# A change to a kernel

A Trainium2 kernel in raw Bass for eight cores. Each change is traced through the code before it is run; then its result is given, and at the end why.

## The inputs

From the reference program:

~~~python
D_MODEL = 1024
BATCH = 16
SEQ = 2048
DEPTH = 1
CHUNK = 64
CONV_CH = D_MODEL
CONV_WIDTH = 31
RET_HEADS = 4
RET_DK = D_MODEL // RET_HEADS
RET_DV = 2 * RET_DK
RET_QK = RET_HEADS * RET_DK
RET_V = RET_HEADS * RET_DV
FFN_HIDDEN = 2816
FFN_CONV_WIDTH = 3
PLE_DIM = 256
ROPE_BASE = 10000.0
LN_EPS = 1e-5
DEEPNORM_ALPHA = (2.0 * DEPTH) ** 0.25
DEEPNORM_BETA = (8.0 * DEPTH) ** -0.25
SPLIT_IDX = (
    CONV_CH,
    2 * CONV_CH,
    2 * CONV_CH + RET_QK,
    2 * CONV_CH + 2 * RET_QK,
    2 * CONV_CH + 2 * RET_QK + RET_V,
    2 * CONV_CH + 2 * RET_QK + 2 * RET_V,
    2 * CONV_CH + 2 * RET_QK + 2 * RET_V + D_MODEL,
)
IN_COLS = 2 * CONV_CH + 2 * RET_QK + 2 * RET_V + 2 * D_MODEL
def setup_inputs(seed: int = 0) -> dict:
    key = jax.random.key(seed)
    ks = jax.random.split(key, 32)
    f32 = jnp.float32
    L = DEPTH
    x = jax.random.normal(ks[0], (BATCH, SEQ, D_MODEL), f32)
    offsets = jax.random.randint(ks[1], (BATCH, 1), 0, 64) * CHUNK
    positions = (offsets + jnp.arange(SEQ, dtype=jnp.int32)[None, :]).astype(jnp.int32)
    p = jax.random.normal(ks[2], (DEPTH, BATCH, SEQ, PLE_DIM), f32)
    beta = DEEPNORM_BETA
    def gain(k, shape):
        return 1.0 + 0.05 * jax.random.normal(k, shape, f32)
    def small(k, shape):
        return 0.02 * jax.random.normal(k, shape, f32)
    return {
        'x': x,
        'positions': positions,
        'p': p,
        'ln0_g': gain(ks[3], (D_MODEL,)),
        'ln0_b': small(ks[4], (D_MODEL,)),
        'w_in': jax.random.normal(ks[5], (L, D_MODEL, IN_COLS), f32) * D_MODEL ** -0.5,
        'b_gate': small(ks[6], (L, 2, D_MODEL)),
        'conv_dw_w': jax.random.normal(ks[7], (L, CONV_WIDTH, CONV_CH), f32) * CONV_WIDTH ** -0.5,
        'conv_dw_b': small(ks[8], (L, CONV_CH)),
        'conv_ln_g': gain(ks[9], (L, CONV_CH)),
        'conv_ln_b': small(ks[10], (L, CONV_CH)),
        'w_conv_o': _xavier(ks[11], (L, CONV_CH, D_MODEL), beta),
        'b_conv_o': small(ks[12], (L, D_MODEL)),
        'ret_gn_g': gain(ks[13], (L, RET_HEADS, RET_DV)),
        'w_ret_o': _xavier(ks[14], (L, RET_V, D_MODEL), beta),
        'w_out': _xavier(ks[15], (L, D_MODEL, D_MODEL), beta),
        'ln1_g': gain(ks[16], (L, D_MODEL)),
        'ln1_b': small(ks[17], (L, D_MODEL)),
        'w_ffn_up': _xavier(ks[18], (L, D_MODEL, 2 * FFN_HIDDEN), beta),
        'ffn_dw_w': jax.random.normal(ks[19], (L, FFN_CONV_WIDTH, 2 * FFN_HIDDEN), f32) * FFN_CONV_WIDTH ** -0.5,
        'ffn_dw_b': small(ks[20], (L, 2 * FFN_HIDDEN)),
        'w_ffn_down': _xavier(ks[21], (L, FFN_HIDDEN, D_MODEL), beta),
        'w_ple': _xavier(ks[22], (L, PLE_DIM, D_MODEL), beta),
        'w_ple_gate': jax.random.normal(ks[23], (L, D_MODEL, D_MODEL), f32) * D_MODEL ** -0.5,
        'b_ple_gate': small(ks[24], (L, D_MODEL)),
        'ln2_g': gain(ks[25], (L, D_MODEL)),
        'ln2_b': small(ks[26], (L, D_MODEL)),
    }
~~~

## The kernel

This version passes the check below. Parts that the changes do not touch are left out, as marked.

~~~python
import contextlib
import numpy as np
import concourse.bass as bass
import concourse.mybir as mybir
from concourse.bass_utils import run_bass_kernel_spmd
F32 = mybir.dt.float32
BF16 = mybir.dt.bfloat16
I32 = mybir.dt.int32
AF = mybir.ActivationFunctionType
ALU = mybir.AluOpType
NCORES = 8
D = 1024
SEQ = 2048
TB = 512
NBLK = 8
TOK = 4096
H = 4
# ... lines 18 to 20 left out
NSLOT = 6
# ... lines 22 to 40 left out
NW = len(WALL)
# ... lines 42 to 46 left out
    for i, key in enumerate(WALL):
# ... lines 48 to 116 left out
    P = np.zeros((128, NP), np.float32)
# ... lines 118 to 140 left out
class Ring:
# ... lines 142 to 147 left out
    def take(self, key):
        assert key not in self.at, key
        self.at[key] = (self.count % self.n, self.count // self.n)
        self.count += 1
    def slot(self, key):
# ... lines 153 to 156 left out
    def freed(self, key):
        s, turn = self.at[key]
        return self.frees[s], turn + 1
# ... lines 160 to 164 left out
    def full_sem(self, key):
        return self.fulls[self.at[key][0]]
    def free_sem(self, key):
        return self.frees[self.at[key][0]]
def build_nc(nblk=NBLK):
# ... lines 170 to 179 left out
    wb_d = nc.dram_tensor("weights_bf", [NW, 128, 2048], BF16).ap()
# ... lines 181 to 184 left out
    with contextlib.ExitStack() as st:
# ... lines 186 to 189 left out
        def sem(name):
            return st.enter_context(nc.semaphore(name))
# ... lines 192 to 196 left out
        ONB = sb("ONB", [128, 128], BF16)
# ... lines 198 to 200 left out
        SF = sb("SF", [128, H, 2, 512], F32)
        WR = sb("WR", [128, NSLOT, 2048], BF16)
        BB = sb("BB", [128, 8, TB], BF16)
        XFS = sb("XFS", [128, 10240], BF16)
        UM = sb("UM", [128, 8 * 544], BF16)
        UH = sb("UH", [128, 8, 30], BF16)
        CS = sb("CS", [128, 2, TB], F32)
        RET = sb("RET", [128, 23296], BF16)
        Y32 = sb("Y32", [128, 8, TB], F32)
        FR = sb("FR", [128, 8, TB], F32)
# ... lines 211 to 222 left out
        U = UM[:].rearrange("p (f t) -> p f t", f=8)
# ... lines 224 to 237 left out
        A2 = FR[:].rearrange("p (s a) t -> p s a t", s=4)
        FRB = FR[:].rearrange("p a t -> p (a t)").bitcast(BF16)
        TH = T[:].rearrange("p t c -> p (t c)").bitcast(BF16)
        YBS = [FRB[:, 0:4096].rearrange("p (f t) -> p f t", f=8), TH[:, 0:4096].rearrange("p (f t) -> p f t", f=8)]
# ... lines 242 to 254 stand in the diff
        assert len(STAGE) == NW
# ... lines 256 to 261 stand in the diff
        COS = CS[:, 0, :]
        SIN = CS[:, 1, :]
        def pc(name, f=None, n=1):
            o, w = PCOLS[name]
            if f is None:
                return PAR[:, o:o + w]
            return PAR[:, o + f:o + f + n]
        def lnc(kind, tt, c, n=1):
            o = 128 + kind * 64 + tt * 16 + c
# ... lines 271 to 274 left out
        P = Ring(nc, st, "ps", 8)
        def bank(key):
            return PS[P.slot(key)]
        def bankb(key):
            return PS[P.slot(key)][:].bitcast(BF16)
        c_par, c_mk, c_id = sem("par_here"), sem("mask_here"), sem("ident_here")
        ones_made, cw_made, cw_kept = sem("ones_made"), sem("conv_weights_made"), sem("conv_weights_kept")
        negh_made, id4_made = sem("negh_made"), sem("id4_made")
        st_here = {r: sem("stage_here_" + r) for r in REGION}
        act_cast, dve_cast = sem("act_cast"), sem("dve_cast")
        w_kept = [sem("w_kept%d" % i) for i in range(NSLOT)]
        w_full = [sem("w_full%d" % i) for i in range(NSLOT)]
        dn_used = sem("dn_used")
        x0_here = [sem("x0_here%d" % i) for i in range(4)]
        x_here = [sem("x_here%d" % i) for i in range(4)]
        h_gone = [sem("h_gone%d" % i) for i in range(4)]
        r_here = [sem("res_here%d" % i) for i in range(4)]
        o_gone = [sem("o_gone%d" % i) for i in range(4)]
        pos_here, p_here = sem("pos_here"), sem("p_here")
        gv_here, bv_here = sem("gv_here"), sem("bv_here")
        l_var = [sem("ln%d_var" % i) for i in range(3)]
        l_rs = [sem("ln%d_rstd" % i) for i in range(3)]
        l_norm = [sem("ln%d_norm" % i) for i in range(3)]
        h_made, xb_made, xb1_made, h1_made, o_made = sem("h_made"), sem("xb_made"), sem("xb1_made"), sem("h1_made"), sem("o_made")
        b1_mul = sem("ln1_scaled")
        e_made, e_gone = sem("end_made"), sem("end_gone")
        r_arg, r_cs = sem("rope_arg"), sem("rope_cs")
        rot_m, qk_made = sem("rot_mul"), sem("qk_made")
        sb0_made, sb1_made = sem("state_start_bf"), sem("state_mid_bf")
        y_var, y_rs, rb_made = sem("y_var"), sem("y_rstd"), sem("rb_made")
# ... lines 305 to 310 stand in the diff
        f_corr, f_acc, f_conv, f_silu, f_hid = sem("ffn_halo"), sem("ffn_acc"), sem("ffn_conv"), sem("ffn_silu"), sem("ffn_hid")
        g_tanh, t_add = sem("pgate_tanh"), sem("ple_add")
        v_step, p_step = sem("dve_step"), sem("pool_step")
# ... lines 314 to 317 left out
        def nonfirst(b):
            return sum(1 for i in range(b) if not first(i))
        GSEQ, BSEQ = [("g0", 0)], [("b0", 0)]
        for b in range(nblk):
            if b > 0 and b + 1 < nblk:
# ... lines 323 to 334 left out
        wslot = []
        wturn = []
        wprev = []
        staged = []
# ... lines 339 to 344 left out
        def stage_user(i):
            return max((k for k in range(i) if STAGE[k] == STAGE[i]), default=None)
        def by_dve(k):
            return JOBS[k][0] == 0 and WALL[JOBS[k][1]][0] == "uv"
        def cast_done(k):
            n = sum(1 for j in range(k + 1) if by_dve(j) == by_dve(k))
            return (dve_cast if by_dve(k) else act_cast), n
        def written_back(k):
            return JOBS[k][0] == 1 or JOBS[k][1] not in LATER
# ... lines 354 to 360 left out
        def _(pe):
            def take(key):
                P.take(key)
                if P.turn(key):
                    pe.wait_ge(*P.before(key))
                return PS[P.slot(key)]
# ... lines 367 to 388 left out
            def pair(b, name, i, X, keys):
                W = chunk(b, (name, i), 8, keys[1])
                for q in range(2):
                    bk = take(keys[q])
                    mm8(bk[:], W, slice(q * 128, (q + 1) * 128), X).then_inc(P.full_sem(keys[q]), 1)
            def xt(b):
                for tt in range(4):
# ... lines 396 to 401 left out
                    ins.then_inc(P.full_sem(key), 1)
            def h1t(b, tt):
# ... lines 404 to 409 left out
                ins.then_inc(P.full_sem(key), 1)
            def conv_first(b):
                for tt in range(4):
                    pe.wait_ge(*P.freed(("xt", b, tt)))
# ... lines 414 to 428 left out
            def conv(b):
                for f in range(8):
                    key = ("dw", b, f)
# ... lines 432 to 434 left out
                    elif f % 2 == 0:
                        W = chunk(b, ("cw", f // 2), 64, ("dw", b, f + 1))
                    if f % 4 == 0:
                        if b == 0:
                            pe.wait_ge(ur0_here[f // 4], 256)
                        else:
                            pe.wait_ge(ur_here[f // 4], 256 * b)
                    bk = take(key)
                    for kq in range(8):
                        for g in range(4):
                            ins = pe.matmul(bk[32 * g:32 * g + 32, :], lhsT=W[:, (f % 2) * 32 + g * 8 + kq, :],
# ... lines 446 to 452 stand in the diff
                    bk = take(key)
                    for f in range(8):
                        ins = pe.matmul(bk[:], lhsT=ONB[:], rhs=X[:, f, :], start=f == 0, stop=f == 7)
                    ins.then_inc(P.full_sem(key), 1)
# ... lines 457 to 459 left out
            def head_vg(b, h, part):
                W = [chunk(b, ("vg"[part], h, kq), 4, ("vg", b, h, part, 3)) for kq in range(2)]
                for tt in range(4):
# ... lines 463 to 465 left out
                    bk = take(key)
                    for kt in range(8):
                        ins = pe.matmul(bk[:], lhsT=BB[:, kt, tt * 128:(tt + 1) * 128], rhs=W[kt // 4][:, kt % 4, :],
                                        start=kt == 0, stop=kt == 7)
                    ins.then_inc(P.full_sem(key), 1)
            def scores(b, h):
# ... lines 472 to 479 left out
                ins.then_inc(P.full_sem(key), 1)
                for c in range(2):
                    key = ("sc", b, h, c)
                    bk = take(key)
# ... lines 484 to 488 left out
                    ins.then_inc(P.full_sem(key), 1)
            def sums(b, h, c):
                n = 4 * b + h
                if c == 0:
                    pe.wait_ge(*P.freed(("kt", b, h)))
                    pe.wait_ge(*P.freed(("vg", b, h, 0, 3)))
                for d in range(0 if c == 1 and last(b) else 2):
                    key = ("pk", b, h, c, d)
                    bk = take(key)
# ... lines 498 to 500 left out
                    ins.then_inc(P.full_sem(key), 1)
                pe.wait_ge(*P.freed(("sc", b, h, c)))
# ... lines 503 to 505 left out
                elif inter:
                    pe.wait_ge(sb0_made, 2 * (4 * nonfirst(b) + h) + 2)
                for it in range(2):
                    tt = 2 * c + it
                    key = ("y", b, h, tt)
                    bk = take(key)
# ... lines 512 to 532 left out
            def gate_co(b, mp):
                Wg = chunk(b, ("ga", mp), 8, ("ga", b, 2 * mp + 1))
                Wc = chunk(b, ("co", mp), 8, ("co", b, 2 * mp + 1))
                for q in range(2):
                    m = 2 * mp + q
                    cols = slice(q * 128, (q + 1) * 128)
                    bk = take(("ga", b, m))
# ... lines 540 to 542 left out
                    bk = take(("co", b, m))
# ... lines 544 to 550 left out
            for b in range(nblk):
# ... lines 552 to 581 left out
                for m in range(8):
                    key = ("ro", b, m)
                    W = chunk(b, ("ro", m), 16, key)
                    bk = take(key)
                    for kt in range(16):
                        ins = pe.matmul(bk[:], lhsT=W[:, kt, :], rhs=RTT[:, kt, :], start=kt == 0, stop=kt == 15)
                    ins.then_inc(P.full_sem(key), 1)
# ... lines 589 to 591 left out
                for tt in range(4):
                    for half in range(2):
# ... lines 594 to 599 left out
                        bk = take(key)
# ... lines 601 to 603 left out
                        ins.then_inc(P.full_sem(key), 1)
# ... lines 605 to 609 left out
                for tt in range(4):
                    pe.wait_ge(*P.freed(("h1t", b, tt)))
                for jp in range(11):
                    Wu = [chunk(b, (("ug", "uv")[part], jp), 8, ("up", b, jp * 2 + 1, part)) for part in range(2)]
                    for q in range(2):
                        for part in range(2):
                            key = ("up", b, jp * 2 + q, part)
                            bk = take(key)
                            mm8(bk[:], Wu[part], slice(q * 128, (q + 1) * 128), BA).then_inc(P.full_sem(key), 1)
# ... lines 619 to 627 left out
                ins.then_inc(P.full_sem(key), 1)
                Wp = chunk(b, ("ple",), 2, ("pp", b, 1, 3))
                for half in range(2):
                    W = [chunk(b, ("pg", half, kq), 4, ("pg", b, half, 3)) for kq in range(2)]
                    for tt in range(4):
                        tok = slice(tt * 128, (tt + 1) * 128)
                        key = ("pg", b, half, tt)
                        bk = take(key)
                        for kt in range(8):
                            ins = pe.matmul(bk[:], lhsT=BA[:, kt, tok], rhs=W[kt // 4][:, kt % 4, :], start=kt == 0, stop=kt == 7)
                        ins.then_inc(P.full_sem(key), 1)
                        if half == 0 and tt == 0:
                            pe.wait_ge(*P.freed(("pt", b)))
                        key = ("pp", b, half, tt)
                        bk = take(key)
# ... lines 643 to 650 stand in the diff
                        W = {}
                        for tt in range(4):
                            for c in range(6):
                                if tt == 0:
                                    W[c] = chunk(b, ("dn", half, c), 4, keys[3])
                                    pe.wait_ge(f_hid, NJ * (b + 1))
                                if c == 0:
                                    bk = take(keys[tt])
                                for k in range(4 if c < 5 else 2):
                                    j = 4 * c + k
                                    ins = pe.matmul(bk[:], lhsT=HID[:, j, tt * 128:(tt + 1) * 128], rhs=W[c][:, k, :], start=j == 0, stop=j == NJ - 1)
                            ins.then_inc(P.full_sem(keys[tt]), 1)
                        break
                    for c in range(6):
# ... lines 665 to 667 left out
                        if c == 0:
                            bks = [take(k) for k in keys]
                        pe.wait_ge(f_hid, NJ * b + 4 * c + nj)
                        for tt in range(4):
# ... lines 672 to 674 left out
                            if c == 5:
                                ins.then_inc(P.full_sem(keys[tt]), 1)
# ... lines 677 to 682 left out
        def slot_free(eng, n):
            p = wprev[n]
            if p is None:
                return
            last = wlast[p]
            if last[0] is dn_used:
# ... lines 689 to 691 left out
            if p in staged and written_back(staged.index(p)):
                eng.wait_ge(*kept(staged.index(p)))
        @block.scalar
        def _(act):
            def cast(b, i):
                if (b, i) not in JOBS:
                    return
                k = JOBS.index((b, i))
                assert not by_dve(k)
# ... lines 701 to 706 stand in the diff
                               scale=lnc(kind, tt, 14)).then_inc(l_norm[kind], 1)
            def xt_out(b, tt):
                key = ("xt", b, tt)
# ... lines 710 to 717 left out
            def conv_gate(b, f):
                key = ("cg", b, f)
                act.wait_ge(*P.full(key))
                if f >= 4:
                    act.wait_ge(*P.freed(("cv", b, f - 4)))
# ... lines 723 to 725 left out
            def conv_out(b, f):
# ... lines 727 to 730 left out
                act.activation(out=Y32[:, f, :], in_=bank(key)[:], func=AF.Identity, bias=pc("cdb", f)).then_inc(c_y, 1)
# ... lines 732 to 734 left out
                act.activation(out=SQS[b == 0][:, f, :], in_=bank(key)[:], func=AF.Square, bias=pc("cdb", f)).then_inc(P.free_sem(key), 1)
# ... lines 736 to 740 left out
            def conv_silu(b):
                act.preload_act_table_set("sqrt_and_others")
                act.wait_ge(*P.freed(("e", b)))
                act.activation(out=ST[:, 1, :], in_=ST[:, 1, :], func=AF.Sqrt, bias=pc("eps", 0)).then_inc(ln_sd, 1)
                act.preload_act_table_set("silu_and_others")
                for f in range(8):
                    act.wait_ge(c_norm, 8 * b + f + 1)
                    act.activation(out=BA[:, f, :], in_=Y32[:, f, :], func=AF.Silu, bias=pc("clb", f), scale=pc("clg", f)).then_inc(c_silu, 1)
# ... lines 749 to 754 left out
            def state_start(b, h):
# ... lines 756 to 761 left out
                for d in range(2):
                    act.wait_ge(*P.freed(("pk", b - 1, h, 1, d)))
                    act.activation(out=SBF[:, 0, d, :], in_=SF[:, h, d, :], func=AF.Copy).then_inc(sb0_made, 1)
# ... lines 765 to 833 left out
            for b in range(nblk):
# ... lines 835 to 915 left out
                if not first(b):
                    act.wait_ge(f_corr, nonfirst(b) + 1)
# ... lines 918 to 940 left out
                if b == 0:
                    act.wait_ge(*cast_done(79))
                if b + 1 < nblk:
# ... lines 944 to 949 left out
                act.activation(out=PT[:], in_=bankb(key).rearrange("p (k t) -> p k t", k=2), func=AF.Copy).then_inc(P.free_sem(key), 1)
                cast(b, 81)
                cast(b, 82)
# ... lines 953 to 959 stand in the diff
                    if i == 7:
                        for k in range(84, 89):
                            cast(b, k)
                if b + 1 < nblk:
# ... lines 964 to 966 left out
        def _(dve):
            done = [0]
            def step(ins):
                ins.then_inc(v_step, 1)
                done[0] += 1
            def settle():
                dve.wait_ge(v_step, done[0])
            def tt2(out, in0, in1, op):
                return dve.tensor_tensor(out=out, in0=in0, in1=in1, op=op)
            def stt(out, in0, scalar, in1, op0, op1):
                return dve.scalar_tensor_tensor(out=out, in0=in0, scalar=scalar, in1=in1, op0=op0, op1=op1)
            def stats(kind, b, tt):
# ... lines 979 to 981 left out
                dve.bn_aggr(out=lnc(kind, tt, 12, 2), in_=lnc(kind, tt, 0, 12)).then_inc(l_var[kind], 1)
# ... lines 983 to 988 left out
            def x0_gain(tt):
                dve.wait_ge(*gv_at("g0", 0))
                dve.wait_ge(l_var[0], tt + 1)
                step(stt(T[:, tt, :], T[:, tt, :], lnc(0, tt, 12), GV[:], ALU.subtract, ALU.mult))
            def x0_cast(tt):
                settle()
                dve.wait_ge(*bv_at("b0", 0))
                dve.wait_ge(l_rs[0], tt + 1)
                stt(XB[:, tt, :], T[:, tt, :], lnc(0, tt, 14), BV[:], ALU.mult, ALU.add).then_inc(xb_made, 1)
            def x_cast(b, tt):
                dve.wait_ge(*h_at(b, tt))
                dve.tensor_copy(out=XB[:, tt, :], in_=T[:, tt, :]).then_inc(xb_made, 1)
            def u_halo(b):
                dve.memset(U[:, :, 542:544], 0.0)
                if first(b):
                    dve.memset(U[:, :, 0:30], 0.0).then_inc(halo_u, 1)
                else:
                    settle()
                    dve.tensor_copy(out=U[:, :, 0:30], in_=UH[:]).then_inc(halo_u, 1)
            def conv_val(b, f):
                key = ("cv", b, f)
                dve.wait_ge(*P.full(key))
                dve.wait_ge(*P.freed(("cg", b, f)))
                stt(U[:, f, 30:542], FC[:, f % 4, :], 1.0, bank(key)[:], ALU.add, ALU.mult).then_inc(P.free_sem(key), 1)
            def u_keep(b):
                if b + 1 < nblk and not first(b + 1):
                    dve.wait_ge(*P.freed(("cv", b, 7)))
                    step(dve.tensor_copy(out=UH[:], in_=U[:, :, 512:542]))
            def cast(i):
                assert by_dve(i)
                dve.wait_ge(*stage_full(i))
                slot_free(dve, staged[i])
                dve.tensor_copy(out=WR[:, wslot[staged[i]], :], in_=stage_of(i)).then_inc(dve_cast, 1)
            def conv_yb(b, f):
                if b == 0 and f == 0:
                    for tt in range(4):
                        dve.wait_ge(h_gone[tt], 16)
                dve.wait_ge(c_y, 8 * b + f + 1)
                dve.tensor_copy(out=YBS[b == 0][:, f, :], in_=Y32[:, f, :]).then_inc(yb_made, 1)
            def conv_var(b):
                ke, km = ("e", b), ("m", b)
                dve.wait_ge(*P.full(ke))
                dve.wait_ge(*P.freed(km))
                tt2(ST[:, 1, :], bank(ke)[:], ST[:, 1, :], ALU.subtract).then_inc(P.free_sem(ke), 1)
            def conv_norm(b):
                for f in range(8):
                    step(tt2(Y32[:, f, :], Y32[:, f, :], ST[:, 0, :], ALU.subtract))
# ... lines 1036 to 1039 left out
                for f in range(8):
                    tt2(Y32[:, f, :], Y32[:, f, :], ST[:, 1, :], ALU.mult).then_inc(c_norm, 1)
            def rope_arg(b):
# ... lines 1043 to 1052 left out
                for which in range(2):
# ... lines 1054 to 1069 left out
                    stt(src, cs, float(2 * np.pi), src, ALU.mult, ALU.add).then_inc(r_arg, 1)
# ... lines 1071 to 1188 left out
            for b in range(nblk):
# ... lines 1190 to 1230 left out
                for m in range(8):
# ... lines 1232 to 1238 left out
                    stt(FC[:, 2 + m % 2, :], FR[:, m, :], 1.0, bank(key)[:], ALU.add, ALU.mult).then_inc(P.free_sem(key), 1)
                    dve.wait_ge(*P.freed(key))
                    tt2(MIX[:, m, :], FC[:, 2 + m % 2, :], Y32[:, m, :], ALU.add).then_inc(mix_made, 1)
# ... lines 1242 to 1274 left out
                else:
# ... lines 1276 to 1278 left out
                    settle()
                    step(tt2(CORR[:, :, :, 0], CORR[:, :, :, 0], CORR[:, :, :, 1], ALU.add))
                    settle()
                    tt2(CORR[:, :, :, 1], ZV[:, :, :, 1], FW[:, :, :, 0], ALU.mult).then_inc(f_corr, 1)
                    dve.wait_ge(f_corr, nonfirst(b) + 1)
                for j in range(NJ):
# ... lines 1285 to 1288 left out
                    for part in range(2):
                        dve.wait_ge(f_acc, 44 * b + 2 * j + part + 1)
                        step(stt(A[:, part, 1:512], bank(keys[part])[:, 0:511], w1[part], A[:, part, 1:512], ALU.mult, ALU.add))
                    for part in range(2):
                        settle()
                        stt(A[:, part, 2:512], bank(keys[part])[:, 0:510], w0[part], A[:, part, 2:512], ALU.mult, ALU.add).then_inc(P.free_sem(keys[part]), 1)
                    dve.wait_ge(*P.freed(keys[0]))
                    dve.wait_ge(*P.freed(keys[1]))
# ... lines 1297 to 1305 stand in the diff
                    dve.wait_ge(*P.full(key))
                    if i == 0:
                        dve.wait_ge(*gv_at("bpg", b))
                    if i >= 4:
                        dve.wait_ge(t_add, 8 * b + i - 3)
                    tt2(FC[:, i % 4, :], bank(key)[:], GV[:, half * 512:half * 512 + 512], ALU.add).then_inc(P.free_sem(key), 1)
                def ple(i):
# ... lines 1313 to 1317 left out
                    stt(FC[:, i % 4, :], FC[:, i % 4, :], 1.0, bank(key)[:], ALU.add, ALU.mult).then_inc(P.free_sem(key), 1)
                    dve.wait_ge(*P.freed(key))
                    dve.wait_ge(h1_made, 4 * b + tt + 1)
                    stt(T[:, tt, hs], FC[:, i % 4, :], float(0.5 / ALPHA), T[:, tt, hs], ALU.mult, ALU.add).then_inc(t_add, 1)
                for i in range(8):
# ... lines 1323 to 1329 stand in the diff
                    conv_norm(b + 1)
                    rope_arg(b + 1)
                dn_out(b, 0)
                if b + 1 < nblk:
                    dn_out(b, 1)
            b = nblk - 1
            for tt in range(4):
                dve.wait_ge(*P.freed(("dn", b, 0, tt)))
                step(dve.bn_stats(out=lnc(2, tt, 0, 6), in_=T[:, tt, 0:512]))
            dve.wait_ge(*gv_at("g2", b))
            dve.wait_ge(*bv_at("b2", b))
            for tt in range(4):
# ... lines 1342 to 1344 left out
                stt(T[:, tt, 512:1024], bank(key)[:], float(1.0 / ALPHA), T[:, tt, 512:1024], ALU.mult, ALU.add).then_inc(P.free_sem(key), 1)
                dve.wait_ge(*P.freed(key))
                step(dve.bn_stats(out=lnc(2, tt, 6, 6), in_=T[:, tt, 512:1024]))
# ... lines 1348 to 1353 left out
                for half in range(2):
                    hs = slice(half * 512, half * 512 + 512)
                    stt(T[:, tt, hs], T[:, tt, hs], lnc(2, tt, 14), BV[:, hs], ALU.mult, ALU.add).then_inc(e_made, 1)
        @block.gpsimd
        def _(pool):
            done = [0]
            def step(ins):
                ins.then_inc(p_step, 1)
                done[0] += 1
            def settle():
                pool.wait_ge(p_step, done[0])
            def tt2(out, in0, in1, op):
                return pool.tensor_tensor(out=out, in0=in0, in1=in1, op=op)
            def rstd(kind, b, tt):
                pool.wait_ge(l_var[kind], 4 * b + tt + 1)
# ... lines 1369 to 1374 left out
                pool.tensor_scalar(out=lnc(kind, tt, 15), in0=lnc(kind, tt, 12), scalar1=-1.0, scalar2=r, op0=ALU.mult,
                                   op1=ALU.mult).then_inc(l_rs[kind], 1)
            def y_rstd(b, h, c):
                n = 4 * b + h
                pool.wait_ge(y_var, 4 * n + 2 * c + 2)
                if n >= 2:
                    m = n - 2
                    pool.wait_ge(*P.freed(("y", m // 4, m % 4, 2 * c + 1)))
# ... lines 1383 to 1392 left out
            def rotated(b, h, which):
# ... lines 1394 to 1396 left out
                tt2(dst[:, 0, :], FC[:, 0, :], FC[:, 1, :], ALU.subtract).then_inc(qk_made, 1)
                pool.wait_ge(*P.freed(("qk", b, h, which, 0)))
                tt2(dst[:, 1, :], FC[:, 2, :], FC[:, 3, :], ALU.add).then_inc(qk_made, 1)
# ... lines 1400 to 1405 left out
            def rows(b, tt):
                r0 = b * TB + tt * 128
                return slice(r0, r0 + 128)
            def h_make(b, tt):
# ... lines 1410 to 1414 left out
                tt2(T[:, tt, :], T[:, tt, :], BV[:], ALU.add).then_inc(h_made, 1)
# ... lines 1416 to 1419 left out
            def out_make(b, tt):
# ... lines 1421 to 1423 left out
                step(tt2(T[:, tt, :], T[:, tt, :], GV[:], ALU.mult))
                settle()
                tt2(T[:, tt, :], T[:, tt, :], BV[:], ALU.add).then_inc(o_made, 1)
# ... lines 1427 to 1430 left out
            def x_load(b, tt):
                if b == 1:
                    pool.wait_ge(h_gone[tt], 16)
                    pool.wait_ge(xb_made, tt + 1)
                    pool.wait_ge(*cast_done(19 + tt // 2))
                else:
                    pool.wait_ge(o_gone[tt], 16 * (b - 1))
                pool.dma_start(out=T[:, tt, :], in_=x_d[rows(b, tt), :]).then_inc(x_here[tt], 16)
            def ga_plus(b, m):
# ... lines 1440 to 1445 stand in the diff
            pool.dma_start(out=IDB[:], in_=id_d).then_inc(c_id, 16)
            pool.memset(NEGH[:], -0.5).then_inc(negh_made, 1)
            load_g("g0")
# ... lines 1449 to 1454 left out
            for q in range(4):
                n = slice(64 * q, 64 * q + 64)
                tt2(CWB[:, n, :], ID4[:].unsqueeze(1).broadcast_to([128, 64, 32]),
                    pc("cdw", 64 * q, 64).unsqueeze(2).broadcast_to([128, 64, 32]), ALU.mult).then_inc(cw_made, 1)
            for tt in range(4):
                pool.wait_ge(xb_made, tt + 1)
                step(pool.tensor_scalar(out=T[:, tt, :], in0=T[:, tt, :], scalar1=lnc(0, tt, 14), scalar2=1.0, op0=ALU.mult, op1=ALU.mult))
                settle()
                tt2(T[:, tt, :], T[:, tt, :], BV[:], ALU.add).then_inc(h_made, 1)
                h_store(0, tt)
            pool.wait_ge(halo_u, 1)
            pool.wait_ge(*cast_done(6))
            for k in range(32):
                if k % 16 == 0:
                    pool.wait_ge(*P.freed(("cv", 0, 3 + 4 * (k // 16))))
                half, g, tap = k // 16, k // 4 % 4, k % 4
                pool.dma_start(out=UR[half][32 * tap:32 * tap + 32, :, g, :],
                               in_=U[32 * g:32 * g + 32, 4 * half:4 * half + 4, tap:tap + 540]).then_inc(ur0_here[half], 16)
            for b in range(nblk):
                nxt = b + 1 < nblk
# ... lines 1475 to 1525 left out
                if nxt:
# ... lines 1527 to 1537 left out
                load_g("bpg")
                load_b("b2")
                pool.wait_ge(c_norm, 8 * (b + 1))
                pool.dma_start(out=PL, in_=p_d[b * TB:(b + 1) * TB, :].rearrange("(t p) c -> p t c", p=128)).then_inc(p_here, 16)
# ... lines 1542 to 1547 stand in the diff
                rstd(2, nblk - 1, tt)
            for tt in range(4):
                pool.wait_ge(o_gone[tt], 16 * (nblk - 1))
        @block.sync
        def _(sp):
            def shift_copy(b, i):
                if i == 0:
                    sp.wait_ge(halo_u, b + 1)
                    if b == 1:
                        sp.wait_ge(*cast_done(57))
                        sp.wait_ge(*cast_done(56))
                    sp.wait_ge(*P.full(("h1t", b - 1, 3)))
                if i % 16 == 0:
                    sp.wait_ge(*P.freed(("cv", b, 3 + 4 * (i // 16))))
                half, g, tap = i // 16, i // 4 % 4, i % 4
                sp.dma_start(out=UR[half][32 * tap:32 * tap + 32, :, g, :],
                             in_=U[32 * g:32 * g + 32, 4 * half:4 * half + 4, tap:tap + 540]).then_inc(ur_here[half], 16)
            def stage_load(k):
                again, i = JOBS[k]
# ... lines 1567 to 1573 stand in the diff
                    sp.wait_ge(*P.full(("e", 0)))
                if k == NW:
                    sp.wait_ge(*P.full(("e", 1)))
                    sp.wait_ge(c_silu, 16)
                if k in (22, 23):
                    sp.wait_ge(c_silu, 8)
                if k == 36:
                    sp.wait_ge(*P.full(("dw", 0, 7)))
                if k in (46, 47) or (again and 44 <= i < 56):
                    sp.wait_ge(*P.freed(("rt", again, 3, 1)))
                if k in (58, 59):
                    sp.wait_ge(mix_made, 8)
                if again and 79 <= i < 80:
                    sp.wait_ge(*P.freed(("wo", 1, 3, 1)))
                if k == 80 or (again and i > 80):
                    for half in range(2):
                        sp.wait_ge(ur_here[half], 256 * (again + 1))
# ... lines 1591 to 1602 stand in the diff
                    if b + 1 < nblk:
                        sp.wait_ge(h_gone[tt], 16 * (b + 2))
                        sp.wait_ge(xb_made, 4 * (b + 1) + tt + 1)
                    else:
                        sp.wait_ge(o_gone[tt], 16 * b)
                    r0 = b * TB + tt * 128
                    sp.dma_start(out=T[:, tt, :], in_=hs_d[r0:r0 + 128, :]).then_inc(r_here[tt], 16)
# ... lines 1610 to 1615 left out
                sp.dma_start(out=T[:, tt, :], in_=x_d[tt * 128:(tt + 1) * 128, :]).then_inc(x0_here[tt], 16)
            for tt in range(4):
                sp.wait_ge(x0_here[tt], 16)
            for i in range(7):
# ... lines 1620 to 1628 stand in the diff
                if wturn[n] is not None and name not in seen:
                    seen.add(name)
                    first_read.add((b, name))
            for n, (b, name) in enumerate(wq):
                s = wslot[n]
                if name == ("ro", 3):
                    residual(b)
                if name[0] in ("ug", "uv") and name[1] >= 3 and b + 1 < nblk:
# ... lines 1637 to 1639 left out
                if name == ("ple",) and b + 1 < nblk:
                    pos_load(b + 1)
                if wturn[n] is None:
                    i = staged.index(n)
# ... lines 1644 to 1654 stand in the diff
                        sp.dma_start(out=cw_d.rearrange("n p c -> p n c"), in_=FRB.rearrange("p (n c) -> p n c", n=4)).then_inc(cw_kept, 16)
                    continue
                if n < staged[NW - 1]:
                    ahead = sum(1 for k in staged if k < n) + (2 if name[0] in ("cg", "cv") else 1)
# ... lines 1659 to 1667 stand in the diff
                else:
                    i = WIDX[name]
                    src = wb_d[i]
# ... lines 1671 to 1673 left out
                sp.dma_start(out=WR[:, s, 0:sz], in_=src[:, 0:sz]).then_inc(w_full[s], 16)
            for tt in range(4):
                for half in range(2):
                    r0 = (nblk - 1) * TB + tt * 128
                    hs = slice(half * 512, half * 512 + 512)
                    sp.wait_ge(e_made, 2 * tt + half + 1)
                    sp.dma_start(out=out_d[r0:r0 + 128, hs], in_=T[:, tt, hs]).then_inc(e_gone, 16)
# ... lines 1681 to 1685 left out
    P, mk = _pack_params(inp)
# ... lines 1687 to 1714 left out
~~~

## The check

Each version is built for the chip and then run in the instruction-level simulator with its race detector on. The run must end, and the outputs must be finite and agree with the reference within bounds. A version can fail by a data race, a semaphore race, a deadlock, NaN or inf, wrong values, a read of memory that it has not written, or a refusal by the build. The simulator fills memory that was never written with NaN and refuses most reads of bytes that still belong to an earlier tile.

## Change 1, to the kernel above

~~~diff
--- before.py
+++ after.py
@@ -242,13 +242,14 @@
         SQS = [FRB[:, 4096:8192].rearrange("p (f t) -> p f t", f=8), TH[:, 4096:8192].rearrange("p (f t) -> p f t", f=8)]
         REGION = {
             "t0": T[:, 0:2, :].rearrange("p t c -> p (t c)"), "t1": T[:, 2:4, :].rearrange("p t c -> p (t c)"),
+            "s2": SF[:, 0:2, :, :].rearrange("p h d e -> p (h d e)"),
             "s": SF[:, 2:4, :, :].rearrange("p h d e -> p (h d e)"),
             "r0": RET[:, 0:4096].bitcast(F32), "r1": RET[:, 4096:8192].bitcast(F32),
             "ra": RET[:, 11264:15360].bitcast(F32), "rb": RET[:, 15360:19456].bitcast(F32),
             "f0": FR[:, 0:4, :].rearrange("p a t -> p (a t)"), "f1": FR[:, 4:8, :].rearrange("p a t -> p (a t)"),
             "y0": Y32[:, 0:4, :].rearrange("p a t -> p (a t)"), "y1": Y32[:, 4:8, :].rearrange("p a t -> p (a t)"),
             "u": UM[:, 0:4096].bitcast(F32), "x": XFS[:, 0:4096].bitcast(F32)}
-        STAGE = ("s y0 y1 r0 r1 ra rb s y0 y1 r0 r1 s y0 f0 f1 r0 r1 s t0 t1 r1 y0 y1 f0 f1 s r1 y0 y1 f0 f1 "
+        STAGE = ("s y0 y1 r0 r1 ra rb s y0 y1 r0 r1 s y0 s2 u r0 r1 s t0 t1 r1 y0 y1 f0 f1 s r1 y0 y1 f0 f1 "
                  "y0 y1 f0 f1 u f0 f1 u f0 f1 u f0 f1 u ra rb u ra rb ra rb ra rb ra "
                  "rb ra y0 y1 y0 y1 y0 y1 y0 y1 y0 y1 y0 y1 y0 y1 y0 y1 y0 y1 y0 y1 "
                  "y0 y1 u ra rb x u ra rb x u ra rb x u ra rb").split()
@@ -256,6 +257,8 @@
         LATER = []
         JOBS = [(0, i) for i in range(NW)]
         assert len(STAGE) == len(JOBS)
+        YS, QS = FR[:, 0, :], FR[:, 1, :]
+        YSB, QSB = FRB[:, 2048:2560], FRB[:, 2560:3072]
         CWB = FRB.rearrange("p (n c) -> p n c", c=32)
         PL = ST[:, 0, :].bitcast(BF16).rearrange("p (t c) -> p t c", t=4)
         ZH = ZHT[:, :].rearrange("p (c t) -> p c t", c=44)
@@ -305,6 +308,7 @@
         cg_made, halo_u = sem("cg_tanh"), sem("halo_u")
         ur0_here = [sem("ur0_here%d" % i) for i in range(2)]
         ur_here = [sem("ur_here%d" % i) for i in range(2)]
+        ys_made, qs_made = sem("conv_y_sum"), sem("conv_square_sum")
         c_y, yb_made = sem("conv_y"), sem("conv_yb")
         ln_sd, ln_rs, c_norm, c_silu = sem("cln_sd"), sem("cln_rs"), sem("conv_norm"), sem("conv_silu")
         ta_made, tp_made, tb_made, mix_made = sem("ga_tanh"), sem("ga_plus"), sem("gb_tanh"), sem("mix_made")
@@ -446,7 +450,15 @@
                                             rhs=UR[f // 4][:, f % 4, g, 4 * kq:4 * kq + 512], start=kq == 0, stop=kq == 7)
                     ins.then_inc(P.full_sem(key), 1)
             def conv_stats(b):
-                pe.wait_ge(yb_made, 8 * (b + 1))
+                if b > 0:
+                    pe.wait_ge(ys_made, b)
+                    pe.wait_ge(qs_made, b)
+                    for kind, X in (("m", YSB), ("e", QSB)):
+                        key = (kind, b)
+                        bk = take(key)
+                        pe.matmul(bk[:], lhsT=ONB[:], rhs=X, start=True, stop=True).then_inc(P.full_sem(key), 1)
+                    return
+                pe.wait_ge(yb_made, 8)
                 pe.wait_ge(*P.freed(("dw", b, 7)))
                 for kind, X in (("m", YBS[b == 0]), ("e", SQS[b == 0])):
                     key = (kind, b)
@@ -643,8 +655,8 @@
                         for k in range(2):
                             ins = pe.matmul(bk[:], lhsT=PT[:, k, tok], rhs=Wp[:, k, half * 512:(half + 1) * 512], start=k == 0, stop=k == 1)
                         ins.then_inc(P.full_sem(key), 1)
-                    if half == 0 and b + 1 < nblk:
-                        conv_stats(b + 1)
+                        if half == 1 and tt == 1 and b + 1 < nblk:
+                            conv_stats(b + 1)
                 for half in range(2):
                     keys = [("dn", b, half, tt) for tt in range(4)]
                     if half == 1 and b == nblk - 1:
@@ -701,6 +713,15 @@
                 act.wait_ge(*stage_full(k))
                 slot_free(act, staged[k])
                 act.activation(out=WR[:, wslot[staged[k]], :], in_=stage_of(k), func=AF.Copy).then_inc(act_cast, 1)
+                if k > 0 and by_dve(k - 1):
+                    write_back(k - 1)
+                write_back(k)
+            def write_back(k):
+                if not written_back(k):
+                    return
+                slot = wslot[staged[k]]
+                act.wait_ge(*cast_done(k))
+                act.dma_start(out=wb_d[JOBS[k][1]], in_=WR[:, slot, :]).then_inc(w_kept[slot], 16)
             def normalise(kind, b, tt):
                 act.wait_ge(l_rs[kind], 4 * b + tt + 1)
                 act.activation(out=T[:, tt, :], in_=T[:, tt, :], func=AF.Identity, bias=lnc(kind, tt, 15),
@@ -953,7 +974,7 @@
                 for i in range(8):
                     act.wait_ge(*P.freed(("pg", b, i // 4, i % 4)))
                     act.activation(out=FC[:, i % 4, :], in_=FC[:, i % 4, :], func=AF.Tanh, scale=0.5).then_inc(g_tanh, 1)
-                    if i == 3 and b + 1 < nblk:
+                    if i == 5 and b + 1 < nblk:
                         conv_mean(b + 1)
                     if i == 3:
                         cast(b, 83)
@@ -1297,9 +1318,6 @@
                     tt2(A[:, :, 0:2], A[:, :, 0:2], CORR[:, :, j, :], ALU.add).then_inc(f_conv, 1)
                     if b == 0 and j % 2 == 1 and j < 16:
                         cast(62 + j)
-                if b + 1 < nblk:
-                    for f in range(8):
-                        conv_yb(b + 1, f)
                 def bias(i):
                     half, tt = i // 4, i % 4
                     key = ("pg", b, half, tt)
@@ -1323,7 +1341,7 @@
                     bias(i)
                     if i >= 1:
                         ple(i - 1)
-                    if i == 4 and b + 1 < nblk:
+                    if i == 6 and b + 1 < nblk:
                         conv_var(b + 1)
                 ple(7)
                 if b + 1 < nblk:
@@ -1440,6 +1458,27 @@
                 pool.wait_ge(*P.freed(("ga", b, m)))
                 pool.tensor_scalar(out=FC[:, m % 4, :], in0=FC[:, m % 4, :], scalar1=1.0, scalar2=1.0, op0=ALU.add,
                                    op1=ALU.mult).then_inc(tp_made, 1)
+            def conv_sums(b):
+                pool.wait_ge(c_y, 8 * b + 2)
+                step(tt2(YS, Y32[:, 0, :], Y32[:, 1, :], ALU.add))
+                pool.wait_ge(*P.freed(("dw", b, 0)))
+                pool.wait_ge(*P.freed(("dw", b, 1)))
+                step(tt2(QS, SQS[0][:, 0, :], SQS[0][:, 1, :], ALU.add))
+                for f in range(2, 8):
+                    pool.wait_ge(c_y, 8 * b + f + 1)
+                    pool.wait_ge(p_step, done[0] - 1)
+                    ins = tt2(YSB if f == 7 else YS, YS, Y32[:, f, :], ALU.add)
+                    if f == 7:
+                        ins.then_inc(ys_made, 1)
+                    else:
+                        step(ins)
+                    pool.wait_ge(*P.freed(("dw", b, f)))
+                    pool.wait_ge(p_step, done[0] - (f < 7))
+                    ins = tt2(QSB if f == 7 else QS, QS, SQS[0][:, f, :], ALU.add)
+                    if f == 7:
+                        ins.then_inc(qs_made, 1)
+                    else:
+                        step(ins)
             def h1_add(b, tt):
                 pool.wait_ge(xb1_made, 4 * b + tt + 1)
                 tt2(T[:, tt, :], T[:, tt, :], BV[:], ALU.add).then_inc(h1_made, 1)
@@ -1542,6 +1581,8 @@
                 for j in range(NJ):
                     pool.wait_ge(f_silu, NJ * b + j + 1)
                     tt2(HID[:, j, :], A2[:, j % 4, 0, :], A2[:, j % 4, 1, :], ALU.mult).then_inc(f_hid, 1)
+                if nxt:
+                    conv_sums(b + 1)
                 pool.wait_ge(*P.freed(("pg", b, 1, 3)))
                 load_g("g2")
             for tt in range(4):
@@ -1567,7 +1608,10 @@
                 p = stage_user(k)
                 if p is not None:
                     sp.wait_ge(*cast_done(p))
-                if k in (14, 15):
+                if k == 15:
+                    for half in range(2):
+                        sp.wait_ge(ur0_here[half], 256)
+                if k in (24, 25):
                     sp.wait_ge(cw_kept, 16)
                     sp.wait_ge(*P.full(("dw", 0, 7)))
                 if k in (19, 20):
@@ -1591,12 +1635,6 @@
                 if k in (81, 82, 83) or (again and i > 80):
                     sp.wait_ge(*P.full(("dw", again + 1, 7)))
                 sp.dma_start(out=stage_of(k), in_=wf_d[i]).then_inc(st_here[STAGE[k]], 16)
-            def write_back(k):
-                if not written_back(k):
-                    return
-                s = wslot[staged[k]]
-                sp.wait_ge(*cast_done(k))
-                sp.dma_start(out=wb_d[JOBS[k][1]], in_=WR[:, s, :]).then_inc(w_kept[s], 16)
             def residual(b):
                 for tt in range(4):
                     sp.wait_ge(h_gone[tt], 16 * (b + 1))
@@ -1620,9 +1658,7 @@
                 stage_load(i)
             pos_load(0)
             sp.dma_start(out=MK[:].rearrange("p h i -> p (h i)"), in_=mk_d).then_inc(c_mk, 16)
-            back = 0
             loaded = 7
-            cast_seen = -1
             seen = set()
             first_read = set()
             for n, (b, name) in enumerate(wq):
@@ -1644,11 +1680,6 @@
                     if i >= loaded:
                         stage_load(i)
                         loaded = i + 1
-                    p = stage_user(i)
-                    cast_seen = max(cast_seen, i - 6, -1 if p is None else p)
-                    while back <= cast_seen:
-                        write_back(back)
-                        back += 1
                     if i == 9:
                         for q in range(4):
                             sp.wait_ge(cw_made, q + 1)
@@ -1659,9 +1690,6 @@
                     while loaded < ahead:
                         stage_load(loaded)
                         loaded += 1
-                while back < len(JOBS) and staged[back] < n:
-                    write_back(back)
-                    back += 1
                 slot_free(sp, n)
                 if name[0] == "cw":
                     src = cw_d[name[1]]
~~~

### Trace

1. Hunks in order.
 - REGION gains `"s2"` (SF heads 0 and 1). STAGE entries 14 and 15 change from f0, f1 to s2, u.
 - New views YS, QS (FR rows 0, 1) and YSB, QSB (FR row 2).
 - New semaphores `ys_made`, `qs_made`.
 - `conv_stats` for b > 0 becomes one matmul per kind, and it moves to half 1, tt 1.
 - `write_back` moves from SP to ACT.
 - `conv_mean` moves to i == 5 and `conv_var` to i == 6. `conv_yb` is dropped for b > 0.
 - Pool gains `conv_sums`, called after the HID loop.
 - `stage_load`: job 15 waits on `ur0_here`; the `cw_kept` wait moves to jobs 24 and 25.
 - SP loses its `back` and `cast_seen` loops.

2. STAGE length. The lines hold 32, 24, 22 and 17 entries, 95 in all, and two were replaced one for one. `st_here` is built from REGION, so s2 has a semaphore. The first f0, f1 entries are now 24 and 25, and those carry the `cw_kept` and `("dw", 0, 7)` waits that protect CWB. This closes.

3. conv_sums bytes. An FR row is 512 fp32, or 1024 bf16, so FRB 2048:3072 is exactly row 2. SQS[0] is FRB 4096:8192, rows 4 to 7, so it does not overlap the sums. Rows 0 to 2 were A2 slots 0 and 1. Pool's own loop waited `f_silu` up to 22 and was their last reader. All operands are in SBUF and lane-local, so Pool can reach them.

4. conv_sums counts, for b' = 1.
 - The first add waits c_y >= 10, which is f = 0 and 1 done.
 - QS waits the frees of dw 0 and dw 1. That increment sits on the Square activation, the writer of SQS.
 - At f = 2 the YS add waits `done - 1`, which covers the first YS step. The QS add waits `done - 1` after another step, which covers the first QS step.
 - At f = 7 the YSB add is not stepped, so the QS wait uses `done - 0`, which covers the last QS step.
 - `ys_made` becomes 1, and PE waits `ys_made, 1`. For b' = 7 both are 7.

5. Does DVE overwrite Y32 while Pool reads it? `conv_norm(b+1)` follows `conv_var`, which waits e full. That matmul waits both `ys_made` and `qs_made`, and those increments follow all of Pool's reads. Ordered.

6. Banks and deadlock around the moved statistics.
 - Takes run pg0 pp0 ... pg5 pp5 m e pg6 pp6 pg7 pp7 dn0..3, over eight banks.
 - m needs pg2 freed and e needs pp2 freed. DVE does both by iteration 3.
 - pg6 needs pg3, and dn2 and dn3 need m and e.
 - ACT reaches `conv_mean` after tanh 5, which needs only bias 5.
 - DVE reaches `conv_var` after bias 6, which needs pg6; PE issues that after e without waiting for e's release.
 - `c_y` for b+1 precedes the tanh loop on ACT, because the earlier version had DVE consume it before bias 0.
 No cycle.

7. write_back on ACT. Odd jobs 57 to 77 are uv jobs cast by DVE, and `cast(k)` on ACT writes k-1 first. `cast(64)` now waits on DVE's cast of 63, which DVE issues at j = 1. If ACT's cast of 62+j sits at even j, the matching f_acc has already been issued. A DVE cast of 63 needs slot partner 57 kept, and that write is issued at `cast(58)`. Job 94 is written by ACT's own cast. ACT's cast positions in the FFN are left out, as are the lines just before the weight reload, so these are not decided here. Nothing printed forms a cycle.

8. s2 in SF heads 0 and 1. Job 14 must be cast before head 0's state is written. Job 26 stages into heads 2 and 3 in the same way. The offset of 12 jobs equals two heads of six chunks (q, k, two v, two g), if that is the order. WALL and the state update are left out. Nothing printed contradicts it.

9. Job 15 in u. The region is `UM[:, 0:4096]`. U has stride 544 per f, so the region holds f = 0 to 6 complete and part of f = 7. Who uses U in block 0?
 - Writers: `conv_val`.
 - Readers: the 32 Pool DMAs into UR, and `u_keep(0)`, which does `dve.tensor_copy(out=UH[:], in_=U[:, :, 512:542])`.
 The second runs because 4096 tokens are two sequences of four blocks, so block 1 is not first. The columns read, 512:542 of f = 0 to 6, lie inside the staged region.

10. What orders the new DMA after those readers? The printed wait is
 `if k == 15: for half in range(2): sp.wait_ge(ur0_here[half], 256)`.
 Each half gets 16 DMAs of 16, that is 256, so the UR copies are complete. The DMAs of half 1 wait `P.freed(("cv", 0, 7))`, which is `conv_val(0, 7)` completing.
 `u_keep(0)` waits the same event, then copies and increments only `v_step`. Of the printed lines, only DVE's `settle` waits on `v_step`. So the copy and the staging DMA both follow `conv_val(0, 7)`, with no wait between them.

11. Is there another chain into SP before job 15? `stage_user(15)` is None, so there is no cast wait there. Earlier SP waits are:
 - `cast_done` of 0 to 4, 7 and 8 for jobs 7 to 13, all ACT casts;
 - `cw_made` at i == 9, from Pool.
 The ACT cast of 8 would help only if ACT first waited on a DVE increment later than `u_keep`; that placement is left out. The e wait comes at jobs 19 and 20, after 15.
 Previously u was first staged at job 36. That came after the e(0) wait at 19, behind `yb_made` 8, and after `c_silu` 8 at 22, which follows `c_norm` from DVE. Moving u to 15 takes it in front of those waits.

12. Does a similar use already exist? Job 80 also waits only `ur_here` directly. However job 79 waits for the cast of 77, done by DVE late in the FFN loop, which can order block 1's `u_keep`. Job 15 has no such companion. Engines synchronise only through semaphores, as the Trainium skill's architecture page states, so a short copy beating a roughly 2 µs DMA is timing and not order.

13. Forecast. The statistics rewrite and the bank order look sound. The ACT write-back rests partly on unseen cast positions. The weak point is the staging DMA for job 15 writing U while `u_keep(0)` may still read columns 512:542, with no printed wait between them. A data race is the likely first failure. A pass remains possible if hidden ACT ordering places cast 8 after a later DVE signal.

Verdict before the run: it fails with a data race (chance of passing: 40 in 100).

### Result

The version failed with a data race.

~~~text
RaceCondition: Single-core race (core 0)
WRITE(UM) without proper synchronization with prior op READ(UM) which is DVE instruction #37, but this WRITE is only synchronized with DVE instructions through #36. The current op is SDMA packets on HWDGE queue of SP (qSPDynamicHW) engines 0,1,2,3,4,5,6,7,8,9,10,11,12,13,14,15 (#23 on engine 0).
Prior Instruction I-24836 : DVE TensorCopy out=[dt.bfloat16@UH_set:[[240, 128], [1, 240]]] in=[dt.bfloat16@UM_set+512:[[4352, 128], [544, 8], [1, 30]]]  update:S[dve_step]++1
Current Instruction I-34593 :  SP DMACopy out=[dt.float32@UM_set:[[2176, 128], [1, 2048]]] in=[dt.float32@weights_set+3932160:[[2048, 128], [1, 2048]]] queue=qSPDynamicHW mode=Copy oob_is_err=True cce_op=AluOpType.bypass single_packet=False ant_dge_precooked=True  update:S[stage_here_u]+=16
~~~

## Trying a fix

Steps 9 to 11 found it: DVE TensorCopy #37 is `u_keep(0)` reading UM columns 512:542. The SP DMACopy on `stage_here_u` is job 15, synchronised only through #36. SP needs a completion count from that copy, because `ur0_here` comes from Pool's DMAs.

~~~diff
--- before.py
+++ after.py
@@ -310,4 +310,5 @@
         ur_here = [sem("ur_here%d" % i) for i in range(2)]
         ys_made, qs_made = sem("conv_y_sum"), sem("conv_square_sum")
+        uh_kept = sem("u_halo_kept")
         c_y, yb_made = sem("conv_y"), sem("conv_yb")
         ln_sd, ln_rs, c_norm, c_silu = sem("cln_sd"), sem("cln_rs"), sem("conv_norm"), sem("conv_silu")
@@ -1026,4 +1027,5 @@
                 else:
                     settle()
+                    dve.wait_ge(uh_kept, nonfirst(b) + 1)
                     dve.tensor_copy(out=U[:, :, 0:30], in_=UH[:]).then_inc(halo_u, 1)
             def conv_val(b, f):
@@ -1035,5 +1037,5 @@
                 if b + 1 < nblk and not first(b + 1):
                     dve.wait_ge(*P.freed(("cv", b, 7)))
-                    step(dve.tensor_copy(out=UH[:], in_=U[:, :, 512:542]))
+                    dve.tensor_copy(out=UH[:], in_=U[:, :, 512:542]).then_inc(uh_kept, 1)
             def cast(i):
                 assert by_dve(i)
@@ -1610,4 +1612,5 @@
                     sp.wait_ge(*cast_done(p))
                 if k == 15:
+                    sp.wait_ge(uh_kept, 1)
                     for half in range(2):
                         sp.wait_ge(ur0_here[half], 256)
~~~

Job 15 now waits for the first halo copy itself. `u_halo(b)` waits for `nonfirst(b) + 1` copies, 1 at block 1 and 4 at block 5, so UH stays ordered and later increments follow counted ones. A deadlock would need `u_keep(0)` to sit behind job 15; the numbers #36 and #37 make that unlikely. The larger risk is a second race in the left-out uses of SF heads 0 and 1 or FR, or in the moved write-backs. Chance of passing: 66 in 100.

The patched version passed the check.

The run confirms that job 15 no longer races with `u_keep(0)` and that no deadlock follows; the patched version was not run on a chip. The patch cures the fault: SP waits for the copy's own completion, and job 15 stays in "u". The DMA no longer overlaps the copy, and the SP instructions behind the wait are held until the copy completes. That the copy does not sit behind job 15 was a guess at left-out lines. The `settle()` kept in `u_halo` no longer counts the copy itself.

## Why change 1 failed

The deciding rule is in the Trainium skill's architecture page: engines synchronise only through semaphores, and unsynchronised access is a real hazard. A chain through one reader of a buffer says nothing of another engine's reader that the same release let go, unless something orders that reader before the first.

In the passing kernel "u" was first staged at job 36, behind `("e", 0)` full at jobs 19 and 20 and `c_silu` 8 at jobs 22 and 23. Both depend on DVE work, likely later than the copy, though where `u_keep` is called is not printed.

A late copy would carry weight bytes into the halo. Whether a chip would ever run it that late was not tried.

The trace in hindsight. Steps 9 to 11 decided it, and the result settles step 11's doubt: no hidden ACT ordering covered the copy.

Step 9, "Writers: `conv_val`", is incomplete: `u_halo`'s two memsets write U in block 0 as well. Step 11's list of earlier SP waits omits the four on `x0_here`. Step 12, "job 80 also waits only `ur_here` directly", is false: the previous user of "u" is job 48, so it also waits `cast_done(48)`. None of these alters the finding.

Steps 7 and 8 rest on left-out cast positions, slots, WALL and state lines; the patched version passed with those parts unchanged. The other counts (95 stages, the bank order, `p_step` 11 and 12 above its count at the start of `conv_sums`, at f = 7) recount correctly.

To carry over. When a staging buffer is moved to an earlier job, list every earlier reader and writer of its bytes on every engine and find what orders each one before the new write: its own completion count, or a later count that is ordered after it. A wait on one reader's completion does not by itself cover another engine's reader released by the same event.
